# A change to a kernel

A Trainium2 kernel in raw Bass. Each change is traced through the code before it is run; then its result is given, and at the end why.

## The inputs

From the reference program:

~~~python
D_MODEL = 1024
BATCH = 1
SEQ = 512
DEPTH = 2
N_EVEN = (DEPTH + 1) // 2
N_ODD = DEPTH // 2
D_PLE = 256
D_FF = 4 * D_MODEL
DN_ALPHA = (2.0 * DEPTH) ** 0.25
DN_BETA = (8.0 * DEPTH) ** -0.25
LN_EPS = 1e-5
NEG = -1e30
A_HEADS = 4
A_DH = D_MODEL // 8
A_W = A_HEADS * A_DH
A_CONV = 4
A_CHUNK = 64
B_HEADS = 8
B_DH = 64
B_W = B_HEADS * B_DH
B_KV = 2
B_HPG = B_HEADS // B_KV
B_KVW = B_KV * B_DH
B_CMP_LEN = 32
B_CMP_STRIDE = 16
B_CMP_HID = 128
B_SEL_BLK = 64
B_SEL_N = 16
B_WIN = 512
B_QBLK = 64
C_HEADS = 8
C_DN = 128
C_DR = 64
C_DV = 128
C_QL = 512
C_KVL = 256
C_IDX_HEADS = 8
C_IDX_DH = 64
C_IDX_DR = 32
C_TOPK = 256
C_QBLK = 128
ROPE_BASE = 10000.0
EVEN_SIZES = (A_W, A_W, A_W, A_W, A_HEADS, A_HEADS, B_W, B_KVW, B_KVW, B_KVW, B_KVW, B_KVW, B_KVW, 3 * B_HEADS)
ODD_SIZES = (C_QL, C_KVL, C_DR, C_IDX_DH, C_IDX_HEADS)
D_MIX = D_MODEL
HG_HEADS = 4
HG_DK = 64
HG_DV = 64
HG_QK = HG_HEADS * HG_DK
HG_W = HG_HEADS * HG_DV
GD_HEADS = 4
GD_DK = 128
GD_DV = 128
def setup_inputs(seed=0):
    out = dict(first_inputs(seed))
    for name, value in second_inputs(seed + 1).items():
        if name != "x":
            out[name + "_2"] = value
    return out
def setup_inputs(seed=0):
    import zlib
    import numpy as np
    out = dict(_drawn_inputs(seed))
    spreads = {}
    factors = {'e_a_i_b': 8.0,
     'e_a_norm': 8.0,
     'e_b_cmp_pos': 8.0,
     'e_b_cmp_w1': 4.584,
     'e_b_g_b': 8.0,
     'o_q_norm': 8.0,
     'o_kv_norm': 8.0,
     'o_w_iq': 3.028,
     'o_ik_g': 8.0,
     'o_ik_b': 8.0,
     'norm_ffn1_2': 4.694,
     'norm_mix_2': 2.804,
     'hg_norm_w_2': 8.0,
     'gd_norm_w_2': 5.548,
     'rg_br_2': 8.0,
     'rg_bi_2': 5.247,
     'norm_ffn2_2': 6.059,
     'norm_final_2': 2.823}
    for name, (base, spread) in spreads.items():
        noise = np.random.default_rng([zlib.crc32(name.encode()), seed]).standard_normal(out[name].shape)
        drawn = base * np.exp(spread * noise) if base else spread * noise
        out[name] = jnp.asarray(drawn.astype(out[name].dtype))
    for name, factor in factors.items():
        out[name] = (out[name] * factor).astype(out[name].dtype)
    return out
~~~

## The kernel

This version passes the check below. Parts that the changes do not touch are left out, as marked.

~~~python
import functools
import itertools
import numpy as np
import concourse.bass as bass
import concourse.mybir as mybir
from concourse.alu_op_type import AluOpType as ALU
from contextlib import ExitStack
F32 = mybir.dt.float32
F32R = mybir.dt.float32r
I32 = mybir.dt.int32
ACT = mybir.ActivationFunctionType
AX = mybir.AxisListType
# ... lines 13 to 68 left out
        self.S, self.step, self.n, self.got, self.prev = S, step, {}, {}, None
    def sig(self, ins, what=None):
# ... lines 71 to 78 left out
    def due(self, what, n=1):
        self.got[what] = self.got.get(what, 0) + n
        return self.got[what]
class Piece:
    def __init__(self, i, load, q, k, c):
        self.i, self.load, self.q, self.k, self.c = i, load, q, k, c
        self.buf = self.after = self.sum = self.form = None
        self.ncol = 512
class Load:
    def __init__(self, i, key, k0, nk, c0, ncol):
        self.i, self.key, self.k0, self.nk, self.c0, self.ncol = i, key, k0, nk, c0, ncol
        self.slot = self.landed = self.before = self.end = self.added = None
class Form:
    def __init__(self, i, what, raw, h, up, after):
        self.i, self.what, self.raw, self.h, self.up, self.after = i, what, raw, h, up, after
        self.sum = self.end = self.uses = None
        self.gated, self.buf = False, i % 4
class Unit:
    def __init__(self, name, h, p):
        self.name, self.h, self.p = name, h, p
        self.pieces, self.forms, self.loads = [], [], {}
class Block(Unit):
    def __init__(self, name, h, p, w, at, count):
        super().__init__(name, h, p)
        self.w, self.at, self.count, self.gated, self.first = w, at, count, at is not None, False
        self.of, self.order = [], WIDER if self.gated and w == 512 else ORDER
PRODUCTS = (("P1", "b11", "a11"), ("N5", "t1", "f5"), ("P6", "t2", "f6"), ("N3", "b22", "f3"),
            ("P7", "t3", "f7"), ("P2", "b21", "a12"), ("N4", "t4", "a22"))
ORDER = (("P1", "b11", "a11"), ("P2", "b21", "a12"), ("N5", "t1", "f5"), ("P6", "t2", "f6"),
         ("N3", "b22", "f3"), ("P7", "t3", "f7"), ("N4", "t4", "a22"))
WIDER = ORDER[0:3] + (ORDER[4], ORDER[3]) + ORDER[5:7]
ONTO = {"P6": "P1", "N3": "N5", "P7": "P6", "N4": "P7"}
# ... lines 111 to 114 left out
def bc(ap, shape):
    return ap.broadcast_to(shape)
# ... lines 117 to 134 left out
def paced(gen, twice=range(6, 16)):
    for s in itertools.count():
        for _ in range(2 if s in twice else 1):
# ... lines 138 to 150 left out
    for _ in range(n):
# ... lines 152 to 167 left out
def item(t):
    i, x = t // 16, t // 2 % 8
    return i, 4 * (x % 2) + x // 2, t % 2
def steps(n, stages):
    for t in range(n + len(stages) - 1):
        for k in reversed(range(len(stages))):
            if 0 <= t - k < n and stages[k] is not None:
# ... lines 175 to 181 stand in the diff
        ld = lins[name] = Load(len(loads), key, k0, nk, c0, ncol)
        loads.append(ld)
        ld.slot = slots.pop(0)
        slots.append(ld.slot)
        ld.before = held.get(ld.slot)
        ld.landed = 16 + (ld.before.landed if ld.before else 0)
        held[ld.slot] = ld
        return ld
    def lin(name, key, nk, c0, ncol, fm, kbase=0, between=()):
        nonlocal n
        L = lins[name] = Lin(name, nk, ncol, fm)
        per, most = (2, 4) if ncol > 128 else (nk, nk)
        for kc in range(0, nk, most):
# ... lines 195 to 199 left out
            ld.end = ("lo", n)
# ... lines 201 to 203 left out
        first = L.pieces[0].i
# ... lines 205 to 225 left out
    def form(what, raw, h, up):
        nonlocal shapes
        f = Form(len(forms), what, raw, h, up, forms[-4].end if len(forms) >= 4 else None)
        if what[0] == "f":
            shapes += 1
            f.sum = shapes
        forms.append(f)
        return f
    def unit(name, key, p, last, h, kbase, up):
        nonlocal n, sums, before
        U = lins[name] = Unit(name, h, p)
        U.before, before = before, U
        for q, k0, c0 in (("b11", 0, 512), ("b22", h, 0), ("t3", 0, 0), ("b21", h, 512)):
            U.loads[q] = load(f"{name}/{q}", key, kbase + k0, h, c0, 512)
        at = {}
        for x, (_, b, f) in enumerate(PRODUCTS):
            U.forms.append(form(f, (last - p) % 2, h, up))
            for q in (0, 2):
                ld = U.loads.get(b)
                pc = Piece(n, ld, q, q, min(2, h - q))
                pc.buf = len(turned) % 3
                pc.after = turned[-3] + 1 if len(turned) >= 3 else None
                turned.append(n)
                at[b, q] = n
                U.pieces.append(pc)
                n += 1
            U.forms[-1].end = n
        sums += 16
        U.done, U.split = sums, {b: at[b, 2] + 1 for b in ("t1", "t2", "t4")}
        for b in ("t1", "t2", "t3", "t4"):
            for q in (0, 2):
                U.pieces[at[b, q] - U.pieces[0].i].sum = (b, sums)
        for q, ld in U.loads.items():
            ld.end = ("lo", at[q, 2] + 1)
    def mlp(l):
        for p in range(4):
# ... lines 262 to 272 left out
            for pc in lins[f"dn{l}{p}1"].pieces[-3:]:
                pc.form = quarters[3].i + 1
# ... lines 275 to 286 left out
    lin("qi", "o_iq", 4, 0, 512, False)
    lin("qr", "o_qb", 4, 1024, 512, False)
    for c in range(2):
        lin(f"va{c}", "o_uv", 2, c * 512, 512, False)
    for c in range(2):
        lin(f"qn{c}", "o_qb", 4, c * 512, 512, True)
    for c in range(2):
# ... lines 294 to 300 stand in the diff
            free = lins[f"wo{l}0b"].pieces[0].i + 1
            begun = [(3, free), (4, free), (5, free), old[0]]
        elif l:
            begun = old + [(3, kept[3] + 1)]
        else:
            begun = old[0:2] + [(12, None), old[2]]
        split_forms = {}
        def piece(ld, q, c, sum_):
            nonlocal n
            pc = Piece(n, ld, q, q, c)
            pc.sum = sum_
            pc.first, pc.ncol = us[-1].first, us[-1].w
            if n < us[0].begin + 4:
                pc.buf, pc.after = begun[n - us[0].begin]
                if pc.buf < 3:
                    turned.append(n)
                    old[[b for b, _ in old].index(pc.buf)] = (pc.buf, n + 1)
            else:
                pc.buf = new[-3] if len(new) >= 3 else 3 + len(new) % 3
                pc.after = kept[pc.buf] + 1 if pc.buf in kept else None
            if pc.buf in (3, 4, 5):
                new.append(pc.buf)
            kept[pc.buf] = n
# ... lines 324 to 330 stand in the diff
            B.first = not us
            us.append(B)
            for q, k0, c0 in (("b11", 0, c1), ("b12", 0, c2), ("b21", h, c1), ("b22", h, c2)):
                B.loads[q] = load(f"{name}/{q}", key, kbase + k0, h, c0, w)
            slots[:] = [B.loads[q].slot for q in (("b12", "b22", "b11", "b21") if B.order is WIDER else ("b12", "b11", "b22", "b21"))]
            per, end = 1024 // w, {}
            for what, b, f in B.order:
                ld = B.loads.get({"t1": "b12", "t2": "b11", "t4": "b21"}.get(b, b))
                of = [piece(ld, q, min(per, h - q), (f"f_{b}", B.count) if b[0] == "t" else None) for q in range(0, h, per)]
                B.of.append(of)
                B.pieces += of
                end[b] = n
            B.split = end
# ... lines 344 to 351 stand in the diff
            end = {what: of[-1].i + 1 for (_, _, what), of in zip(ORDER, B.of)}
            for what, buf, y in (("a11", 0, None), ("f7", 3, 1), ("a12", 1, None), ("f5", 2, 3), ("f6", 0, 2), ("f3", 1, 4), ("a22", 2, None)):
                f = Form(len(forms), what, 0, B.h, None, holds.get(buf))
                f.end, f.gated, f.buf, f.sum = end[what], True, buf, y and shapes + y
                holds[buf] = f.end
                f.uses = {"a11": ("u", b.done), "a12": ("u", b.done + 2)}.get(what)
                forms.append(f)
                B.forms.append(f)
            shapes += 4
# ... lines 361 to 363 left out
        for p in range(3):
            for x in (2 * p, 2 * p + 1):
                w = 512 if x < 5 else 256
                B = block(f"gu{n_}{l}{x}", key, p, 4, 0, 1024 * x, 1024 * x + w, w, 4 * (x % 2))
                B.done = done
                done += w // 256
            if p < 2:
                B = block(f"fd{n_}{l}{p}", f"fd{n_}_{l}", p, 4, 8 * p, 512, 0, 512)
                down(B, *us[-3:-1])
        us[0].split_forms = split_forms
        split_forms.update(zip(("f5", "f3", "f6"), old[1:] + old[0:1] if n_ == 2 else old))
        last = {split_forms[f][0]: of[-1].i + 1 for (_, _, f), of in zip(us[-1].order, us[-1].of) if f in split_forms}
        quarters = []
        for x, a in enumerate(("a11", "a21", "a12", "a22")):
            fo = Form(len(forms), a, 0, 3, None, holds[x])
            fo.gated, fo.buf = True, x
            fo.uses = (("u", us[-1].done), (us[-2].name, "N4", 1), ("u", done), (us[-1].name, "N4", 0))[x]
# ... lines 381 to 383 left out
        for c in range(2):
            L = lins[f"fd{n_}{l}2{c}"] = Lin(f"fd{n_}{l}2{c}", 6, 512, False)
            for kc, m in ((0, 4), (4, 2)):
                ld = load(f"{L.name}/{kc}", f"fd{n_}_{l}", 16 + kc, m, c * 512, 512)
                for q in range(0, m, 2):
                    if not c:
                        pc = Piece(n, ld, q, kc + q, 2)
                        pc.buf = len(turned) % 3
                        pc.after = last[pc.buf]
                        turned.append(n)
                        n += 1
                    else:
                        pc = piece(ld, q, 2, None)
                        pc.k = kc + q
                    L.pieces.append(pc)
                ld.end = ("lo", n)
# ... lines 400 to 403 left out
        for f in quarters:
            f.end = holds[f.buf] = n
# ... lines 406 to 421 left out
    return lins, loads
def layout(nc, ctx):
    K = Bag()
    sb = lambda n, s, d=F32: ctx.enter_context(nc.sbuf_tensor(n, s, d))
    K.RING = sb("ring", [128, NS, SLOT])
    K.X = sb("X", [128, 4, 1024])
    K.C = C = sb("C", [128, NCB])
    K.POS = sb("pos", [128, 4], I32)
    K.SM = SM = sb("small", [128, 256])
    K.eps = SM[:, 202:203]
# ... lines 432 to 434 left out
    split = Region(sb("split0", [128, UP], F32R), sb("split1", [128, NB - UP], F32R))
    K.banks = [ctx.enter_context(nc.psum_tensor(f"ps{i}", [128, 512], F32)) for i in range(8)]
    K.cst = lambda n: C[:, COFF[n][0]:COFF[n][0] + COFF[n][1]]
    K.plain = plain
    half = lambda o, n: split[:, o:o + n]
    fm = lambda o: half(o, 4096).rearrange("p (a b) -> p a b", a=8)
    K.H = (fm(0), fm(4096))
    K.wbuf = [(half(o, 1024), half(o + 1024, 1024)) for o in [at + i * 2048 for at in (WS, UP + 2048, UP + 8192) for i in range(3)] + [UP, UP + 2048, UP + 12288, UP + 14336]]
# ... lines 443 to 458 left out
    M = K.m = Bag()
    M.raw = [A(UP).take(8, 512), A(NB - 4096).take(8, 512)]
    M.form = [tuple(half(UP + 4096 + 2048 * i + o, 1024) for o in (0, 1024)) for i in range(4)]
    M.t1, M.t2, M.sum = A(UP + 12288).take(2048), A(UP + 14336).take(2048), A(UP + 16384).take(1024)
    ar = Arena(split, NB - 4096)
    M.pT = (ar.take(2, 512), ar.take(2, 512))
    F = K.f = Bag()
    F.raw, F.part, F.sum = [A(NB - 4096).take(8, 512)], A(UP + 16384).take(4, 256), A(UP + 16384).take(1024)
    F.form = [tuple(half(UP + 8192 + 2048 * i + o, 1024) for o in (0, 1024)) for i in range(4)]
    F.a11, F.a12 = A(UP).take(4, 256), A(UP + 1024).take(4, 256)
    F.a21, F.a22 = A(UP + 8192).take(4, 256), A(UP + 9216).take(4, 256)
    F.shape, F.sixth = A(UP + 10240).take(4, 256), A(UP + 11264).take(4, 256)
    F.t3, F.t3first = A(UP).take(2048), A(UP + 12288).take(2048)
    def shapes(U):
# ... lines 473 to 475 left out
    F.shapes = shapes
# ... lines 477 to 540 left out
def tensor_program(e, K, S, lins):
# ... lines 542 to 544 left out
    K.turn, K.read = {}, {}
# ... lines 546 to 572 left out
    def tile(L, p, m, src, cols, of):
        hi, lo = (w[:, 0:p.c * L.ncol].rearrange("p (k n) -> p k n", k=p.c) for w in K.wbuf[p.buf])
        at = slice(m * 128, min((m + 1) * 128, L.ncol) if L.fm else (m + 1) * 128)
# ... lines 576 to 587 left out
    def close(L, p, m, i, ms):
        b, end = K.turn[L.name, m], p is L.pieces[-1]
        if m == ms[-1]:
            i.then_inc(S["used"], 1)
# ... lines 592 to 595 left out
    def lin(name, src, ready=None, ms=range(4), mix=None, each=None, of=None, last=None, first=None):
        L, ps = lins[name], lins[name].pieces
        whole = slice(0, 512)
        of = of or ("lin" if last or first or mix is not None else "all")
        if first:
            for u in range(2):
                for x, p in enumerate(ps[0:2]):
                    first(u, x)
                    if u == 0:
                        e.wait_ge(S["lo"], p.i + 1)
# ... lines 606 to 610 left out
        for p in ps[2 if first else 0:len(ps) - (L.tail if last else 0)]:
            e.wait_ge(S["lo"], p.i + 1)
# ... lines 613 to 621 left out
        if last:
            for m in ms:
                for x, p in enumerate(ps[-L.tail:]):
                    if m == ms[0]:
                        e.wait_ge(S["lo"], p.i + 1)
# ... lines 627 to 633 left out
    def quarters(name):
        L = lins[name]
# ... lines 636 to 641 left out
    def block(U, forms, ready, after=None):
        nonlocal partial, early
        nt = U.w // 256 if U.gated else 2
        for r, (what, _, f) in enumerate(U.order):
            begun, ps = ONTO.get(what), U.of[r]
            hi, lo = forms(f)
# ... lines 648 to 650 left out
            for t, p in each:
                if t == 0:
                    e.wait_ge(S["lo"], p.i + 1)
                if p is ps[0] and begun:
                    e.wait_ge(*K.read[U.name, begun, t])
# ... lines 656 to 673 left out
                if t == nt - 1:
                    i.then_inc(S["used"], 1)
# ... lines 676 to 689 left out
    def unit(name):
        nonlocal partial
        U, read = lins[name], {}
        for r, (what, _, _) in enumerate(PRODUCTS):
            f, begun = U.forms[r], {"P6": "P1", "N3": "N5", "P7": "P6", "N4": "P7"}.get(what)
            x = tuple(K.m.formed(f))
            e.wait_ge(S["form"], f.i + 1)
            for p in U.pieces[2 * r:2 * r + 2]:
                e.wait_ge(S["lo"], p.i + 1)
                w = [v[:, 0:p.c * 512].rearrange("p (k n) -> p k n", n=512) for v in K.wbuf[p.buf]]
                for t in range(2):
                    if p.q == 0 and begun:
                        e.wait_ge(S["part"], read[begun, t])
# ... lines 703 to 713 left out
                i.then_inc(S["used"], 1)
# ... lines 715 to 737 left out
        J.name, J.turned, J.last, J.first = name, turned, last, first
# ... lines 739 to 748 left out
    def to_fm(name, src, nf, ready, of="all"):
# ... lines 750 to 757 left out
    def even():
        E = K.e
        to_fm("ex", K.X, 8, lambda j: [(S[f"x{j}"], 16)])
        def blocks():
# ... lines 762 to 770 left out
            for jj in range(2):
                ld = lins[f"cw1{jj}"]
                b = bank("hb", jj, of="mix")
                e.wait_ge(S[f"ring{ld.slot}"], ld.landed)
# ... lines 775 to 874 left out
        first = blocks()
# ... lines 876 to 890 left out
        for _ in attend:
# ... lines 892 to 940 left out
        U = quarters(f"dn{l}30")
# ... lines 942 to 996 left out
        for _ in mix:
# ... lines 998 to 1045 left out
        for _ in range(32):
# ... lines 1047 to 1051 left out
    def ffn(l, w, J, nxt):
        nonlocal shaped
        us = lins[f"ffn{w}{l}"]
        shapes, begun = K.f.shapes(us[0]), shaped
# ... lines 1056 to 1063 left out
        for U in us:
# ... lines 1065 to 1074 left out
    def hybrid(l, J, nxt):
# ... lines 1076 to 1080 left out
        at = lambda i, j: j if i == j else 4 + j * (j - 1) // 2 + i
# ... lines 1082 to 1183 left out
        for _ in mix:
            pass
        CT, P1s, _ = Y.spare(lins[f"wo{l}0a"].pieces[0].buf)
        def gates():
# ... lines 1188 to 1192 left out
            e.wait_ge(S[f"ring{ld.slot}"], ld.landed)
# ... lines 1194 to 1222 left out
        for _ in rounds(24, [None, inv1, None, inv2, None]):
# ... lines 1224 to 1282 left out
def scalar_program(a, K, S, lins):
# ... lines 1284 to 1297 left out
    def split(p):
        ld = p.load
        if p.sum:
            v = K.m.weights(p, p.ncol)
            a.wait_ge(S[p.sum[0]], p.sum[1])
        else:
            v = K.RING[:, ld.slot, p.q * ld.ncol:(p.q + p.c) * ld.ncol]
            if p.q == 0:
                a.wait_ge(S[f"ring{ld.slot}"], ld.landed)
        if p.after is not None:
            a.wait_ge(S["used"], p.after)
# ... lines 1309 to 1311 left out
    def form(f):
        if f.after:
            a.wait_ge(S["used"], f.after)
# ... lines 1315 to 1318 left out
        if f.sum:
            a.wait_ge(S["shape"], f.sum)
# ... lines 1321 to 1375 left out
        for _ in side:
# ... lines 1377 to 1392 left out
    def even():
# ... lines 1394 to 1442 left out
        def blocks():
# ... lines 1444 to 1476 left out
        def cmp_exp(i):
            pc = E.PCs[:, :, 0:31]
# ... lines 1479 to 1502 left out
        first = blocks()
# ... lines 1504 to 1509 left out
        for _ in attend:
# ... lines 1511 to 1555 left out
        for _ in mix:
# ... lines 1557 to 1606 left out
    def half_squares(added):
        for m in range(4):
            a.wait_ge(*added(m))
            act(K.n.xn[:, m, 0:512], X[:, m, 0:512], ACT.Square, "jn_a" if m == 3 else None, accum_out=r0[:, m:m + 1])
            yield
    def rms_root(j, added, pooled=False):
        a.wait_ge(*added(j))
# ... lines 1614 to 1622 left out
    def rms_join(name, then, added, gate=none):
# ... lines 1624 to 1656 left out
    def mlp_ple(l):
# ... lines 1658 to 1669 left out
        def embedded():
            ld = lins[f"pt{l}"]
            a.wait_ge(S[f"ring{ld.slot}"], ld.landed)
# ... lines 1673 to 1709 left out
        added = lambda c: lambda m: (S["ple_x"], 8 * l + 4 * c + m + 1)
# ... lines 1711 to 1837 left out
        for _ in mix:
# ... lines 1839 to 1870 left out
    def ffn(l, w, own, name, then):
        F, us, quarters = K.f, lins[f"ffn{w}{l}"], lins[f"fd{w}{l}20"].forms
        shapes, begun = F.shapes(us[0]), 5 * (2 * l + w - 1)
        def whole():
            for f, src, sums in (("f5", F.shape, 1), ("f3", F.a12, 3), ("f6", F.sixth, 3), ("f7", F.a21, 4), ("a22", F.a22, 4)):
                a.wait_ge(S["h_sum"], begun * 4 // 5 + sums)
                if f in us[0].split_forms:
                    a.wait_ge(S["used"], us[0].split_forms[f][1])
                act(shapes[f][0], src, ACT.Copy, "h_hi")
                yield
        def at(U, t, half):
            return F.raw[0][:, U.at + 2 * t:U.at + 2 * t + 2, 256 * half:256 * half + 256]
# ... lines 1883 to 1887 left out
        def gated(U, half, t):
            a.wait_ge(*(K.read[U.name, "P7", t] if half else emptied(U.name, "N3", t)))
            act(at(U, t, half), at(U, t, half), ACT.Silu, "silu_u")
        def first(U):
            raw(own, 2)
            a.wait_ge(S["xn"], 4 * JOINS.index(own) + 4)
            split(next(below))
            raw(own, 3)
            next(extra)
            split(next(below))
            if U.done:
                a.wait_ge(S["u"], U.done)
# ... lines 1900 to 1906 stand in the diff
            for r in range(2 if U.first else 0, 7):
                if r == 1:
                    if U.done:
                        a.wait_ge(S["u"], U.done)
                    early(U, "P1", lambda t: F.part[:, 2 * t:2 * t + 2, :], 1.0)
                if r == 3:
                    if U.before and not U.before.gated:
                        a.wait_ge(S["form"], U.before.forms[6].i + 1)
                    early(U, "N5", lambda t: at(U, t, 1), 1.0)
                if U.order[r - 1][0] == "P6":
# ... lines 1917 to 1922 stand in the diff
                        gated(U, 0, 1)
                    if wide and r == 6 and y == 0:
                        gated(U, 1, 0)
                        gated(U, 1, 1)
                        if D:
                            form(D.forms[2])
                    if not wide and r >= 5:
                        gated(U, r - 5, 0)
                    if U.first:
                        next(extra, None)
# ... lines 1933 to 1944 left out
        extra, below = whole(), iter(pieces[us[0].begin + 4:])
        first(us[0])
        for U, D in zip(us, us[1:] + [None]):
            if U.gated:
                gate_up(U, D if D and not D.gated else None)
# ... lines 1950 to 1957 left out
        added = lambda m: emptied(f"fd{w}{l}21", m)
        if then:
            rms_join(name, then, added)
            return
        flush()
        for j in range(4):
            rms_root(j, added)
    def hybrid(l):
        nonlocal side
        Y, GD = K.y, K.y.GD
        t0s = [slice(j * 128, (j + 1) * 128) for j in range(4)]
# ... lines 1969 to 1981 left out
        def rows():
            b, t3 = turn[f"hg{l}", 0], Y.GROW[32:36, 1, :]
# ... lines 1984 to 1990 left out
            act(t3, t3, ACT.Exp, scale=-1.0)
# ... lines 1992 to 1994 left out
            act(t3, t3, ACT.Ln, "rw_a", bias=ones[32:36, 0:1])
# ... lines 1996 to 2024 left out
        at = lambda i, j: j if i == j else 4 + j * (j - 1) // 2 + i
# ... lines 2026 to 2118 left out
        for _ in mix:
# ... lines 2120 to 2122 left out
        _, P1s, RAWL = Y.spare(wo[0].buf)
# ... lines 2124 to 2171 left out
        for _ in rounds(24, [None, None, inv, None, None]):
            next(beside, None)
        for _ in beside:
# ... lines 2175 to 2209 left out
        for _ in mix:
# ... lines 2211 to 2226 left out
def vector_program(v, K, S, lins):
# ... lines 2228 to 2240 left out
    def tt(out, a, b, op, sig=None):
        own()
        o.sig(v.tensor_tensor(out, a, b, op), sig)
# ... lines 2244 to 2272 left out
    def split(p):
        ld = p.load
        raw = K.m.weights(p, p.ncol) if p.sum else K.RING[:, ld.slot, p.q * ld.ncol:(p.q + p.c) * ld.ncol]
        hi, lo = (w[:, 0:raw.shape[1]] for w in K.wbuf[p.buf])
        v.wait_ge(S["hi"], p.i + 1)
        tt(lo, raw, f32(hi), ALU.subtract, "lo")
    def form(f):
        hi, lo = K.m.formed(f)
# ... lines 2281 to 2288 left out
    def early(name):
        a11, f5, f6, f3, f7 = lins[name].forms[0:5]
# ... lines 2291 to 2302 left out
    def added(name, alpha, s):
        ADD, SUB = ALU.add, ALU.subtract
        x0 = alpha if lins[name].p == 0 else None
        for what, m, c0, op, first, more in (("P1", 0, 512, ADD, True, True), ("N5", 2, 0, ADD, True, True), ("P6", 0, 0, SUB, True, True),
                                             ("N3", 0, 0, ADD, False, False), ("P7", 2, 0, SUB, False, True),
                                             ("P2", 0, 512, ADD, False, False), ("N4", 2, 512, ADD, True, False)):
# ... lines 2309 to 2316 left out
    def unit(name, alpha, s, then=()):
        nonlocal side
        ps, fs, then, more = lins[name].pieces, lins[name].forms, formed(then), added(name, alpha, s)
# ... lines 2320 to 2338 left out
    def lin(name, evict=None, primed=False, mix=None, then=None, ms=range(4), beside=none):
        nonlocal side
# ... lines 2341 to 2371 left out
        for _ in side:
            pass
    def put(name, dst, nf, gain=None, f0=0, begin=0):
        for f in range(begin, nf):
            b = turn[name, f]
            hi, lo = dst[0][:, f0 + f, :], dst[1][:, f0 + f, :]
            acted()
            if gain is None:
                tt(lo, b.t[:, :], f32(hi), ALU.subtract, b)
            else:
                stt(lo, b.t[:, :], gain[:, f:f + 1], f32(hi), ALU.mult, ALU.subtract, b)
# ... lines 2383 to 2409 left out
    def ln_scaled(j, key):
        ld = lins[key]
        if j == 0:
            v.wait_ge(S[f"ring{ld.slot}"], ld.landed)
        x, g, bt = X[:, j, :], K.RING[:, ld.slot, 0:1024], K.RING[:, ld.slot, 1024:2048]
# ... lines 2415 to 2418 left out
    def turned(name, j, gs=(0, 1)):
        for g in gs:
            at, b = (slice(None), slice(4 * g, 4 * g + 4), slice(j * 128, (j + 1) * 128)), turn[name, j, g]
            acted()
            tt(H[1][at], by4(b.t[:, :]), f32(H[0][at]), ALU.subtract, "fx_lo" if name in FFNS else b)
    def added_up(U, q):
        r = {b: K.RING[:, ld.slot, :] for b, ld in U.loads.items()}
        for b in ("b11", "b12"):
            v.wait_ge(S[f"ring{U.loads[b].slot}"], U.loads[b].landed)
# ... lines 2428 to 2433 stand in the diff
            split(splits[0])
            split(splits[1])
            for j in range(4):
                next(side)
                ln_scaled(j, key)
                if j:
                    turned(name, j - 1)
# ... lines 2441 to 2456 left out
    def rms_scaled(j, ld, sig, pooled=False):
        if j == 0:
            v.wait_ge(S[f"ring{ld.slot}"], ld.landed)
# ... lines 2460 to 2464 left out
        stt(K.n.xn[:, j, :], X[:, j, :], r1[:, j:j + 1], K.RING[:, ld.slot, 0:1024], ALU.mult, ALU.mult, sig)
# ... lines 2466 to 2468 left out
    def rms_join(name, then):
        nonlocal side
        p, ld = lins[then].pieces, lins["g" + name]
# ... lines 2472 to 2509 left out
    def even():
        nonlocal side
# ... lines 2512 to 2516 left out
        put("ex", H, 4, begin=2)
        split(ps[1])
        put("ex", H, 8, begin=4)
# ... lines 2520 to 2554 left out
        def blocks():
# ... lines 2556 to 2606 left out
        def cmp_masked(i):
            pc, rc = E.PCs[:, :, 0:31], E.rcs[:, i, :, :]
# ... lines 2609 to 2615 left out
        def cmp_summed(i):
            pc, rc = E.PCs[:, :, 0:31], E.rcs[:, i, :, :]
# ... lines 2618 to 2664 left out
        first = blocks()
# ... lines 2666 to 2671 left out
        for _ in attend:
# ... lines 2673 to 2714 left out
        def gated(t):
# ... lines 2716 to 2737 left out
        for _ in mix:
# ... lines 2739 to 2743 left out
    def mlp_ple(l):
        nonlocal side
        M = K.m
# ... lines 2747 to 2795 left out
    def odd():
# ... lines 2797 to 2927 left out
        for _ in mix:
# ... lines 2929 to 2944 left out
        def back(t):
# ... lines 2946 to 2948 left out
            at, b = (slice(None), slice(4 * g, 4 * g + 4), slice(i * 128, (i + 1) * 128)), turn["oy", u]
# ... lines 2950 to 2959 left out
    def ffn(l, w, own_, name, then):
        nonlocal side
        F, us, quarters = K.f, lins[f"ffn{w}{l}"], lins[f"fd{w}{l}20"].forms
        shapes, begun = F.shapes(us[0]), 5 * (2 * l + w - 1)
        def rows(j):
            c = slice(128 * (j - 2), 128 * (j - 2) + 128)
            for g in (0, 1):
                v.wait_ge(*emptied(own_, j, g))
            tt(F.shape[:, :, c], F.a21[:, :, c], F.a22[:, :, c], ALU.subtract, "h_sum" if j == 3 else None)
        def whole():
            def lo(f, src, n):
                v.wait_ge(S["h_hi"], begun + n)
                tt(shapes[f][1], src, f32(shapes[f][0]), ALU.subtract, "h_form")
            for g in (0, 1):
# ... lines 2974 to 2981 stand in the diff
            yield
            lo("f6", F.sixth, 3)
            tt(F.a21, F.a11, F.a21, ALU.subtract, "h_sum")
            yield
            lo("f7", F.a21, 4)
            yield
            lo("a22", F.a22, 5)
            yield
        def at(U, t, half):
            return F.raw[0][:, U.at + 2 * t:U.at + 2 * t + 2, 256 * half:256 * half + 256]
        def part(t):
            return F.part[:, 2 * t:2 * t + 2, :]
        def took(U, what, out, op, free=True, ts=None):
# ... lines 2995 to 2998 left out
        def two(U):
# ... lines 3000 to 3002 left out
        def opened(U):
            for t in range(U.w // 256):
                v.wait_ge(*K.read[U.name, "P6", t])
                took(U, "N3", lambda t: at(U, t, 0), ALU.add, ts=(t,))
        def closed(U, t):
            v.wait_ge(S["silu_u"], 2 * U.done + t + 1)
# ... lines 3009 to 3011 left out
        def last(U):
            nt = U.w // 256
            for t in range(nt):
                v.wait_ge(S["silu_u"], 2 * U.done + nt + t + 1)
# ... lines 3016 to 3019 left out
        def onto(U, *what):
            for k in what:
                m, c0, sign = {"P1": (0, 512, 1), "P2": (0, 512, 1), "N5": (2, 0, 1), "P6": (0, 0, -1), "N3": (0, 0, 1), "P7": (2, 0, -1), "N4": (2, 512, 1)}[k]
                for t in range(2):
                    b, x = turn[U.name, k, t], X[:, m + t, c0:c0 + 512]
                    v.wait_ge(*b.full)
                    stt(x, b.t[:, :], 0.5 * sign, x, ALU.mult, ALU.add, "part" if k in ("P1", "N5", "P6", "P7") else b)
# ... lines 3027 to 3030 left out
        def first(U):
            rows(2)
            split(next(below))
            rows(3)
            next(extra)
            split(next(below))
# ... lines 3037 to 3043 stand in the diff
                if r == 0 and U.before.gated:
                    for _ in late:
                        pass
                elif r == 0:
                    next(late)
# ... lines 3049 to 3054 stand in the diff
                        closed(U, 0)
                        split(next(below))
                        seventh(U, 0)
                        closed(U, 1)
                        seventh(U, 1)
                    else:
                        closed(U, 0)
                        seventh(U, 0)
                    split(next(below))
                    continue
                for y, _ in enumerate(() if U.first and r == 2 else U.of[r]):
                    split(next(below))
# ... lines 3067 to 3072 stand in the diff
                        if D:
                            form(D.forms[2])
                        elif after:
                            added_up(after, 0)
                    if U.first:
                        next(extra, None)
                if D and r == 1:
                    form(D.forms[0])
                    tt(K.m.quarter(D.forms[1], "a21"), K.m.quarter(D.forms[1], "a11"), K.m.quarter(D.forms[1], "a21"), ALU.subtract, "shape")
# ... lines 3082 to 3087 left out
        def down(U, late):
            _, f7, _, f5, f6, f3, a22 = U.forms
            q = {a: K.m.quarter(f7, a) for a in ("a11", "a12", "a21", "a22", "sum")}
            for _ in late:
                pass
            stt(q["sum"], q["a21"], -1.0, q["a22"], ALU.mult, ALU.subtract, "shape")
            split(next(below))
            tt(q["a11"], q["sum"], q["a11"], ALU.add, "shape")
            split(next(below))
            form(f5)
# ... lines 3098 to 3101 left out
            tt(q["a12"], q["sum"], q["a12"], ALU.add, "shape")
# ... lines 3103 to 3109 left out
            read(U, "P6")
# ... lines 3111 to 3121 left out
        extra, below, late = whole(), iter(pieces[us[0].begin + 4:]), none
        first(us[0])
        for U, D in zip(us, us[1:] + [None]):
            if U.gated:
                gate_up(U, D if D and not D.gated else None, late)
# ... lines 3127 to 3137 left out
        for j in range(4):
            next(side)
            rms_scaled(j, lins["nfin"], "done")
    def hybrid(l):
        nonlocal side
# ... lines 3143 to 3171 left out
        def rows():
            r, t3, cum = Y.ACC, Y.GROW[32:36, 1, :], Y.GROW[32:36, 0, :]
# ... lines 3174 to 3177 left out
            stt(t3, r, -1.0, r, ALU.mult, ALU.max, "rw_d")
            yield from idle(3)
            told("rw_a")
            stt(t3, r, 0.0, t3, ALU.max, ALU.add)
            ts(t3, t3, SM[32:36, 142:143], -1.0, ALU.mult, ALU.mult)
            for j in range(4):
                scan(cum[:, j * 128:(j + 1) * 128], bc(ones[32:36, 0:1], [4, 128]), t3[:, j * 128:(j + 1) * 128],
# ... lines 3185 to 3202 left out
        at = lambda i, j: j if i == j else 4 + j * (j - 1) // 2 + i
# ... lines 3204 to 3338 left out
        for _ in mix:
# ... lines 3340 to 3342 left out
        _, _, RAWL = Y.spare(wo[0].buf)
# ... lines 3344 to 3395 left out
        for _ in rounds(24, [None, None, None, None, less]):
            next(beside, None)
        for _ in beside:
# ... lines 3399 to 3442 left out
        for x, _ in enumerate(mix):
# ... lines 3444 to 3457 left out
    mlp_ple(0)
    odd()
    mlp_ple(1)
    for l in range(2):
        ffn(l, 1, f"fx1{l}", f"hx{l}", f"h{l}0")
        hybrid(l)
# ... lines 3464 to 3499 stand in the diff
        n = U.h * 512
        t1, t2, t3 = M.t1[:, 0:n], M.t2[:, 0:n], K.RING[:, U.loads["t3"].slot, 0:n]
        b11, b12, b22, b21 = (W["wts"][U.loads[x].i] for x in ("b11", "t3", "b22", "b21"))
        if begun:
            b = K.turn[begun]
            g.wait_ge(S[f"free{b.i}"], b.n + 1)
        else:
            g.wait_ge(S["lo"], U.before.split["t1"])
        g.dma_start(t1, b11).then_inc(S["again1"], 16)
        if not begun:
            g.wait_ge(S["lo"], U.before.split["t4"])
        g.dma_start(t2, b22).then_inc(S["again2"], 16)
        g.wait_ge(S["again1"], U.done)
        g.dma_start(t1, b12, accum_op=ALU.add).then_inc(S["t1"], 16)
        g.wait_ge(S["again2"], U.done)
        g.wait_ge(S["t1"], U.done)
        g.dma_start(t2, t1, accum_op=ALU.add).then_inc(S["t2"], 16)
        ld = U.loads["t3"]
        g.wait_ge(S[f"ring{ld.slot}"], ld.landed)
        g.dma_start(t3, b22, accum_op=ALU.add).then_inc(S["t3"], 16)
        g.wait_ge(S["lo"], U.split["t2"])
        g.wait_ge(S["t2"], U.done)
        g.dma_start(t2, b21, accum_op=ALU.add).then_inc(S["t4"], 16)
# ... lines 3523 to 3538 left out
    def inverse_root(t):
# ... lines 3540 to 3544 left out
        g.tensor_tensor(r, r, bc(E.power, r.shape), ALU.pow).then_inc(S["ml_r"], 1)
    for _ in mlstm_rounds(mask, *[None] * 6, inverse_root, *[None] * 6):
# ... lines 3547 to 3578 left out
        if x == 7:
            rotation(3)
    for p in range(3):
        unit(f"dn1{p}", None if p else ("up100", 0))
    r0, r1 = K.SM[:, 24:28], K.SM[:, 20:24]
    for j in range(4):
        g.wait_ge(S["fx_s"], j + 1)
# ... lines 3586 to 3596 stand in the diff
        g.memset(K.y.GROW, 0.0).then_inc(S["pool"], 1)
        for st in K.y.ST:
            g.memset(st, 0.0).then_inc(S["st"], 1)
        g.wait_ge(S["c2"], 16)
        four = lambda ap: bc(ap.unsqueeze(1), [128, 4, 128])
        by4 = lambda ap: ap.rearrange("p (j t) -> p j t", j=4)
        gnw = K.cst("gnw")[:, 128 * l:128 * l + 128]
# ... lines 3604 to 3609 left out
        CT, _, _ = Y.spare(p0.buf)
# ... lines 3611 to 3616 left out
        def lower(t):
            if t in (0, 4):
                g.wait_ge(S["used"], i0 - (2 if t == 0 else 1))
            if t >= 8:
                g.wait_ge(*K.turn["v1", l, t - 4].full)
            g.tensor_tensor(by4(CT(t)), by4(Y.LT[t % 4]), four(lev(t // 4 + 1)), ALU.mult).then_inc(S["ct"], 1)
        first(0)
        first(1)
        lower(0)
        first(2)
        lower(1)
# ... lines 3628 to 3634 stand in the diff
    lev = COFF["lev"][0]
    s.dma_start(K.C[:, 0:128], W["cb"][:, 0:128]).then_inc(S["id"], 16)
    for j in range(4):
        s.dma_start(K.X[:, j, :], W["x"][:, j, :]).then_inc(S[f"x{j}"], 16)
    for ld, w in zip(loads, W["wts"]):
        if ld.i == 2:
            s.dma_start(K.C[:, 128:lev], W["cb"][:, 128:lev]).then_inc(S["c"], 16)
        if ld.i == 6:
            s.dma_start(K.C[:, lev:], W["cb"][:, lev:]).then_inc(S["c2"], 16)
            s.dma_start(K.POS[:, :], W["pos"]).then_inc(S["pos"], 16)
        if ld.before:
            name, n = ld.before.end
            s.wait_ge(S[name] if isinstance(name, str) else name, n)
            if ld.before.added:
                s.wait_ge(S[ld.before.added[0]], ld.before.added[1])
        s.dma_start(K.RING[:, ld.slot, 0:ld.nk * ld.ncol], w).then_inc(S[f"ring{ld.slot}"], 16)
    for j in range(4):
        s.wait_ge(S["done"], j + 1)
        s.dma_start(W["out"][:, j, :], K.n.xn[:, j, :]).then_inc(S["out"], 16)
    s.wait_ge(S["out"], 64)
SIGNALS = ["id", "c", "c2", "x0", "x1", "x2", "x3", "pos", "act", "dve", "pool", "used", "hi", "lo", "to_act", "to_dve", "e_rows", "conv", "acv", "silu", "n_v", "e_ya", "e_yb", "aog",
           "ml_e", "ml_m", "ml_y", "ml_v", "ml_r", "ml_b", "ml_z", "power", "e_blk", "c_s", "c_e", "c_p", "n_m", "ln_x", "relu", "pt", "ple_x", "cq", "lat", "qrope", "qirope",
           "ix_s", "ix_a", "isc", "gp", "madd", "a_m", "m_v", "od_a", "od_d", "xn", "again1", "again2", "t1", "t2", "t3", "t4", "fx_lo", "f_t1", "f_t2", "f_t3", "f_t4", "f_base", "f_two", "h_sum", "h_hi", "h_form", "early", "silu_u", "u", "shape", "fhi", "form", "part", "jn_a", "jn_d", "fx_s", "fx_m", "fx_r", "hc", "cv", "hi_v", "hp_a", "hp_d", "rw_a", "rw_d", "hv_a", "hv_d", "gp_a", "gp_d", "lr_a", "lr_d", "lru", "grow", "h67", "st", "kd", "hd", "he", "xl",
           "oh", "sq", "bbr", "s0x", "s1", "kw", "xi", "xd", "gz", "gn_a", "gn_d", "ct", "state", "og_t", "og", "done", "out"]
def build(nc, ctx, W, lins, loads):
    K = layout(nc, ctx)
    names = SIGNALS + [f"{k}{i}" for k in ("free", "full") for i in range(8)] + [f"ring{i}" for i in range(NS)]
    S = {n: ctx.enter_context(nc.semaphore("s_" + n)) for n in names}
# ... lines 3663 to 3679 left out
    def _(eng):
        pool_program(eng, K, S, lins, W)
    @block.sync
    def _(eng):
        sync_program(eng, K, S, W, loads)
def const_block(I):
# ... lines 3686 to 3695 left out
    for lv in range(7):
        B = 1 << lv
        same = (s[:, None] // (2 * B)) == (s[None, :] // (2 * B))
        lev[:, lv, :] = same & ((s[:, None] // B) % 2 == 0) & ((s[None, :] // B) % 2 == 1)
# ... lines 3700 to 3740 left out
def matrices(I):
    M = {}
# ... lines 3743 to 3750 left out
    rep = lambda a: np.broadcast_to(np.concatenate([x.reshape(-1) for x in a])[None, :], (128, sum(x.size for x in a)))
# ... lines 3752 to 3788 left out
def kernel(**inputs):
# ... lines 3790 to 3792 left out
    lins, loads = plan()
    M = matrices(I)
# ... lines 3795 to 3800 left out
    with ExitStack() as ctx:
        W = {n: nc.dram_tensor("in_" + n, a.shape, mybir.dt.from_np(a.dtype), kind="ExternalInput").ap()
# ... lines 3803 to 3810 left out
~~~

## The check

Each version is built for the chip and then run in the instruction-level simulator with its race detector on. The run must end, and the outputs must be finite and agree with the reference within bounds. A version can fail by a data race, a semaphore race, a deadlock, NaN or inf, wrong values, a read of memory that it has not written, or a refusal by the build. The simulator fills memory that was never written with NaN and refuses most reads of bytes that still belong to an earlier tile.

## Change 1, to the kernel above

~~~diff
--- before.py
+++ after.py
@@ -175,7 +175,7 @@
                 stages[k](t - k)
 def plan():
     lins, loads, turned, forms, n = {}, [], [], [], 0
-    sums, shapes, before, blocks, summed_up, done, holds = 0, 0, None, 0, 0, 0, {}
+    sums, shapes, before, blocks, summed_up, seconds, downs, done, holds = 0, 0, None, 0, 0, 0, 0, 0, {}
     slots, held, kept = [0, 1, 2, 3], {}, {}
     def load(name, key, k0, nk, c0, ncol):
         assert nk * ncol <= SLOT
@@ -294,7 +294,7 @@
         lin(f"oo{c}", "o_out", 8, c * 512, 512, False, between=[("ln11", "ln1_1", 0, 1, 0, 2048)] if c else ())
     mlp(1)
     def ffn(l, n_):
-        nonlocal n, blocks, summed_up, shapes, done
+        nonlocal n, blocks, summed_up, seconds, downs, shapes, done
         key, new, us = f"fgu{n_}_{l}", [], []
         old = [(len(turned) % 3, turned[-3] + 1), ((len(turned) + 1) % 3, turned[-2] + 1), ((len(turned) + 2) % 3, turned[-1] + 1)]
         if n_ == 2:
@@ -324,7 +324,7 @@
             n += 1
             return pc
         def block(name, key, p, h, kbase, c1, c2, w, at=None):
-            nonlocal blocks, summed_up
+            nonlocal blocks, summed_up, seconds, downs
             blocks += 1
             B = lins[name] = Block(name, h, p, w, at, 16 * blocks)
             B.begin, B.before = n, us[-1] if us else None
@@ -344,8 +344,15 @@
             for pc in B.of[2]:
                 summed_up += 1
                 pc.sum = ("f_t1", summed_up)
+            downs += 16 * (not B.gated)
+            for pc in next(of for (what, _, _), of in zip(B.order, B.of) if what == "P6"):
+                seconds += B.gated
+                pc.sum = ("f_two", seconds) if B.gated else ("f_t2", downs)
+            B.two = pc.sum
             for q, b, added in (("b11", "t2", "f_t4"), ("b12", "t1", None), ("b22", "b22", None), ("b21", "t4", None)):
                 B.loads[q].end, B.loads[q].added = ("lo", end[b]), added and (added, B.count)
+            if B.gated:
+                B.loads["b12"].added = B.loads["b22"].added = B.two
             return B
         def down(B, a, b):
             nonlocal shapes
@@ -1900,7 +1907,6 @@
             early(U, "P1", lambda t: F.part[:, 2 * t:2 * t + 2, :], 1.0)
             next(extra)
             split(next(below))
-            next(extra)
             split(next(below))
         def gate_up(U, D):
             wide = U.order is not ORDER
@@ -1917,6 +1923,8 @@
                     early(U, "P6", lambda t: at(U, t, 0), -1.0)
                 if wide and r == 5:
                     gated(U, 0, 0)
+                if U.first and r > 2:
+                    next(extra, None)
                 for y, _ in enumerate(() if U.first and r == 2 else U.of[r]):
                     split(next(below))
                     if wide and r == 5 and y == 0:
@@ -2428,6 +2436,12 @@
         for p in U.of[2][q:q + 1]:
             c = slice(p.q * U.w, (p.q + p.c) * U.w)
             tt(r["b12"][:, c], r["b12"][:, c], r["b11"][:, c], ALU.add, "f_t1")
+    def second(U, q):
+        r = {b: K.RING[:, ld.slot, :] for b, ld in U.loads.items()}
+        v.wait_ge(S[f"ring{U.loads['b22'].slot}"], U.loads["b22"].landed)
+        p = U.of[2][q]
+        c = slice(p.q * U.w, (p.q + p.c) * U.w)
+        tt(r["b11"][:, c], r["b12"][:, c], r["b22"][:, c], ALU.add, "f_two")
     def ln_join(name, key, splits):
         nonlocal side
         if name != "lx10":
@@ -2974,8 +2988,8 @@
                 for j in (0, 1):
                     v.wait_ge(*emptied(own_, j, g))
                 if g == 0:
+                    lo("f5", F.shape, 1)
                     tt(F.sixth, F.shape, F.a11, ALU.subtract, "h_sum")
-                    lo("f5", F.shape, 1)
             tt(F.a12, F.sixth, F.a12, ALU.add, "h_sum")
             yield
             lo("f3", F.a12, 2)
@@ -3037,7 +3051,6 @@
             next(extra)
             split(next(below))
             split(next(below))
-            next(extra)
         def gate_up(U, D, late):
             wide, after = U.order is not ORDER, us[us.index(U) + 1] if U is not us[-1] else None
             for r in range(2 if U.first else 0, 7):
@@ -3049,6 +3062,13 @@
                     next(late)
                 if r == 2:
                     two(U)
+                    if U.first:
+                        second(U, 0)
+                        second(U, 1)
+                if r == 1 and not wide:
+                    second(U, 0)
+                if U.first and r > 2:
+                    next(extra, None)
                 if r == 5:
                     opened(U)
                     if wide:
@@ -3067,6 +3087,8 @@
                     if r + y == 0 and not U.before.gated:
                         next(late)
                         next(late)
+                    if r == 1 and wide:
+                        second(U, y)
                     if D and r == 4:
                         added_up(after, y)
                     if r == 6 and y == 0:
@@ -3464,36 +3486,22 @@
         ffn(l, 2, f"fx2{l}", "fx11", None if l else "gu110")
 def pool_program(g, K, S, lins, W):
     Y, M = K.y, K.m
-    F, begun = K.f, 0
-    def opened(U):
-        nonlocal begun
-        begun += 16
-        g.wait_ge(S["lo"], U.split["b11"])
-        g.wait_ge(S["f_t1"], U.of[2][-1].sum[1])
-        ld = U.loads["b11"]
-        g.dma_start(K.RING[:, ld.slot, 0:U.h * U.w], W["wts"][U.loads["b12"].i], accum_op=ALU.add).then_inc(S["f_two"], 16)
+    F = K.f
     def block(U):
         n, at = U.h * U.w, {q: K.RING[:, ld.slot, 0:U.h * U.w] for q, ld in U.loads.items()}
         b12, b22 = (W["wts"][U.loads[q].i] for q in ("b12", "b22"))
         t3 = (F.t3first if U.first else F.t3)[:, 0:n]
-        if U.first:
-            g.wait_ge(S["f_two"], begun)
-            g.dma_start(at["b11"], b22, accum_op=ALU.add).then_inc(S["f_t2"], 16)
-            g.wait_ge(S["used"], U.begin)
-            g.dma_start(t3, b22).then_inc(S["f_base"], 16)
-            g.wait_ge(S["f_base"], U.count)
-            g.dma_start(t3, b12, accum_op=ALU.add).then_inc(S["f_t3"], 16)
-        else:
-            g.wait_ge(S["lo"], U.before.split["t3"])
-            g.dma_start(t3, b22).then_inc(S["f_base"], 16)
-            g.wait_ge(S["f_base"], U.count)
-            g.dma_start(t3, b12, accum_op=ALU.add).then_inc(S["f_t3"], 16)
+        g.wait_ge(*((S["used"], U.begin) if U.first else (S["lo"], U.before.split["t3"])))
+        g.dma_start(t3, b22).then_inc(S["f_base"], 16)
+        g.wait_ge(S["f_base"], U.count)
+        g.dma_start(t3, b12, accum_op=ALU.add).then_inc(S["f_t3"], 16)
+        if not U.gated:
             g.wait_ge(S["lo"], U.split["b11"])
             g.wait_ge(S["f_t1"], U.of[2][-1].sum[1])
             g.wait_ge(S["f_t3"], U.count)
             g.dma_start(at["b11"], t3, accum_op=ALU.add).then_inc(S["f_t2"], 16)
         g.wait_ge(S["lo"], U.split["b21"])
-        g.wait_ge(S["f_t2"], U.count)
+        g.wait_ge(S[U.two[0]], U.two[1])
         g.dma_start(at["b21"], at["b11"], accum_op=ALU.add).then_inc(S["f_t4"], 16)
     def unit(name, begun=None):
         U = lins[name]
@@ -3586,11 +3594,7 @@
         g.tensor_scalar(r1[:, j:j + 1], r1[:, j:j + 1], 1.0 / 1024, r0[:, j:j + 1], ALU.mult, ALU.add).then_inc(S["fx_m"], 1)
         g.wait_ge(S["fx_m"], j + 1)
         g.tensor_tensor(r1[:, j:j + 1], r1[:, j:j + 1], E.power, ALU.pow).then_inc(S["fx_r"], 1)
-        if j == 1:
-            opened(lins["ffn10"][0])
     for l in range(2):
-        if l:
-            opened(lins["ffn11"][0])
         for U in lins[f"ffn1{l}"]:
             block(U)
         g.wait_ge(*K.turn[f"hx{l}", 3, 1].full)
@@ -3628,7 +3632,6 @@
         first(3)
         for t in range(2, 24):
             lower(t)
-        opened(lins[f"ffn2{l}"][0])
         for U in lins[f"ffn2{l}"]:
             block(U)
 def sync_program(s, K, S, W, loads):
~~~

### Trace

1. The diff in order.
- `plan`: new counters `seconds`, `downs`.
- `ffn` and `block`: both names made nonlocal.
- `block` tail: P6 pieces get `("f_two", seconds)` if gated, else `("f_t2", downs)`; `B.two` is kept, and gated `b12` and `b22` get `added = B.two`.
- Scalar `first`: one `next(extra)` fewer.
- Scalar `gate_up`: one more at each `r > 2` of the first block.
- Vector: new `second(U, q)`, writing ring b11 from b12 and b22.
- Vector `whole`: `lo("f5")` before the `F.sixth` subtract.
- Vector `first`/`gate_up`: one `next(extra)` moved, calls of `second` added.
- Pool: `opened` removed at three places; `block` makes the b11 DMA only for down blocks.

2. Arithmetic of t2. Before, a gated b11 became b11+b12+b22 by accumulating DMAs. Now `added_up` leaves b12+b11 in b12, and `second` writes b12+b22 to b11, the same sum, in another order of rounding except in the first block of each ffn. Down blocks still add t3 = b22+b12 onto b11. The algebra holds.

3. Counts. A block with w=512, h=4 has per=2, so P6 has two pieces and `seconds` rises by 2. The first call site is `second(U, 0)`, `second(U, 1)`; later wide blocks call it for y=0,1 at r=1, again 2. The narrow block (x=5, w=256) has per=4 and one piece, and `if r == 1 and not wide` calls once. Does a narrow block have a D? Down blocks exist for p<2 only, after x=1 and x=3; the narrow block is last. `f_t2` has 16 per down block and `downs` rises by 16. Each wait value equals what its only incrementing stream reaches.

4. Does `second` come before every split of P6? WIDER is P1,P2,N5,N3,P6,P7,N4, pieces 0..13 in pairs. First block: 0..3 come from the join and `first` splits 4..7 (t1, b22). At r=2 nothing is split and `second` runs twice; r=3 splits 8,9 = P6. Then r=4, 5 and 6 take 10,11, 12,13 and the next block's 0,1. Next wide block: r=0 takes 2,3, r=1 takes 4,5, each followed by `second(U, y)`, r=3 takes 8,9. Narrow block: pieces 0,1 are already split, r=0 takes 2 (t1), r=1 calls `second` and then splits 3 = P6. No vector split waits for a scalar split that waits for a later `second`.

5. Hazards of the write to b11. The readers are P1's scalar and vector splits and `added_up`. The vector split waits `S["hi"]`, so the scalar read is over, and `tt` calls `own()` ahead of its own operation. `second` starts after the t1 split of the same chunk, whose `hi` needed `f_t1`, so b12 is already summed. Chunk columns come from `U.of[2][q]`, the same as in `added_up`, within 2048. b22 is covered by the wait on its ring landing. The operands are fp32 SBUF tiles on VectorE, which is legal, and the output coincides with neither input.

6. Can the ring reload b12 or b22 while `second` reads? After a WIDER block `slots` is b12,b22,b11,b21, so the next b11 and b12 replace b12 and b22. Sync waits `ld.before.end` and then `ld.before.added`, now `f_two`. The next b21 replaces b11 and waits `f_t4`, whose DMA waited `U.two`. After the narrow block the Lin loads inherit the same waits. The slots are closed by those lines.

7. Could the landing wait of b22 deadlock? For x1, b22 replaces x0's b21, released by `lo` after piece 13, split at x0's r=5. Sync first passes b21, which needs x0's `f_t4`; that needs `f_two` = 2, from r=2, and the P2 split. Everything it waits on precedes x1's r=1. For the first block b22 was already read by splits 6,7.

8. The moved `extra`. Vector segments: S1 (f5, sixth, a12), S2 f3, S3 f6 and a21, S4 f7, S5 a22. New order: S1 in `first`; r=3: S2, split 8, S3, split 9, S4; r=4: S5. Scalar, taking its y loop to hold the printed trailing `next(extra, None)`: f5 and f3 in `first`; r=3: f6, split 8, f7, split 9, a22. f7 needs h_sum 4 from S3, after vector split 8, which scalar has supplied. S4 needs h_hi 4, from before scalar split 9. S5 needs h_hi 5, after split 9. The interleaving advances.

9. `lo("f5")` in front: it waits `begun + 1`, given by scalar f5, which needs h_sum 1 from `rows(3)` and the `used` wait of `split_forms`. Scalar f3 needs h_sum 3, reached at the end of S1. Scalar r=3 waits N5, whose form f5 is complete after S1. N3's form f3 now follows `two(U)`; its lines are left out, while N3 itself is consumed in `opened` at r=5.

10. Do later reads of `F.a11`/`F.a12` meet the F.t3 DMA at UP? x1's DMA waits `lo` past x0's t3, pieces 10,11, split at r=4. S2 and S3 read a12 and a11 at r=3, and scalar f3 comes earlier still. No overlap.

11. Waits removed on Pool: lo of b11, f_t1 and f_two before the first t3 DMA. That DMA writes UP+12288..14336 and still waits `used >= U.begin`, so every earlier weight piece was consumed by TensorE, M.t1 included. Buffer 12 starts at UP+14336, outside it. Which hybrid scratch lies there is in left-out lines. For `at["b21"] += at["b11"]` the gated wait is `f_two`, raised at completion of the writing instruction. The down b11 DMA keeps its three waits, and its completion is taken at the full 16, as the Trainium skill's DMA page on the increment of 16 demands.

12. `K.m.weights(p, ...)` is left out. Pieces of t2 carry `load = b11`, enough to locate the bytes, but whether the name in `p.sum` is also looked up is not shown.

13. Weighing: no fault follows from the printed lines. The riskiest new access is the VectorE write of b11 with reads of b12 and b22; it is closed by the `hi` wait of the P1 split and by `B.loads["b12"].added = B.loads["b22"].added = B.two`. Residual risk sits in the scratch under t3first and in `weights`. The forecast is a pass.

Verdict before the run: it passes the check (chance of passing: 82 in 100).

### Result

The version passed the check. It also gave the right result on a Trainium2 chip.

## Why change 1 passed

A near version deadlocked:

~~~text
DeadlockException: Deadlock detected!
simulate(): machine quiescent with 5 timeline(s) still parked — deadlock:
  Core 0: DVE waits for ACT, ACT waits for DVE.
  Core 0: DVE is stuck at I-34400 (EventSemaphore, just before kernel.py:2251): s_hi (Sem112) is 349 and must be >= 350. ACT I-26048 (Activation, kernel.py:1301) would add 1, but comes 1 instruction after I-26047, where ACT is stuck; 416 more instructions would add to it.
[cut]
~~~

From that version to this one:

~~~diff
--- before.py
+++ after.py
@@ -3066,4 +3066,6 @@
                         second(U, 0)
                         second(U, 1)
+                if r == 1 and not wide:
+                    second(U, 0)
                 if U.first and r > 2:
                     next(extra, None)
@@ -3086,5 +3088,5 @@
                         next(late)
                         next(late)
-                    if r == 1:
+                    if r == 1 and wide:
                         second(U, y)
                     if D and r == 4:
~~~

The order that could most easily break is in the narrow block, `x = 5`, `w = 256`. There `per = 1024 // w` is 4 and `h` is 4, so each product has one piece. In `ORDER` these are P1 = 0, P2 = 1, N5 (t1) = 2 and P6 (t2) = 3. The previous wide block's r = 6 splits 0 and 1, r = 0 splits 2, and r = 1 splits 3, which is P6. ScalarE's split of P6 waits on `pc.sum`, here `("f_two", seconds)`. VectorE raises that count only in `second`, and its own split of P6 waits `S["hi"]`. The passing version runs `if r == 1 and not wide: second(U, 0)` ahead of the loop that splits piece 3.

The near version called `second(U, y)` after `split(next(below))` at r = 1 in every gated block but the first, whose loop starts at r = 2. That is harmless in a wide block, where r = 1 takes 4 and 5 and P6 is 8 and 9. In the narrow block VectorE waits for `hi` of P6 while ScalarE waits for `f_two`. The message fits: DVE needs s_hi >= 350 with 349 reached, and ACT is stuck at I-26047, just before I-26048, which would add 1. The semaphore ACT waits on is not named; `f_two` is likely. The deciding rule comes from the code. The near version on a chip: not run.

The trace in hindsight. Step 4 decided it: "r=1 calls `second` and then splits 3 = P6", which is the very order the near version broke.

Step 8 is false in "S1 (f5, sixth, a12), S2 f3 ... S1 in `first`; r=3: S2": vector `first` calls `next(extra)` twice, so S1 and S2 run there. At r = 3 come S3, split 8, S4, split 9, S5. Hence "S3, after vector split 8" (it is before) and "r=4: S5" (r = 3) are false too. Step 9's "form f3 now follows `two(U)`" is false, as S2 precedes it. Step 10's "S2 and S3 read a12 and a11 at r=3" is false for S2. Step 8's conclusion survives, since scalar supplies f6, f7 and a22 in that order; step 10's does too, since S2 reads a12 earlier still, in `first`.

Steps 11 and 12 rested on left-out lines; the passing run and the chip's right result leave no fault seen there.

To carry over. When a sum moves from a DMA onto the engine that also splits the summed piece, check for each block shape that the sum is issued before that engine's split of it. A block with one piece per product brings the split forward to a different step of the loop.
